# A change to a kernel

A Trainium2 kernel in raw Bass. Each change is traced through the code before it is run; then its result is given, and at the end why.

## The inputs

From the reference program:

~~~python
D_MODEL = 2048
BATCH = 1
SEQ = 256
DEPTH = 2
MIX_WIDTH = D_MODEL
SWA_WIDTH = MIX_WIDTH // 2
DN_WIDTH = MIX_WIDTH - SWA_WIDTH
HEAD_DIM = 64
N_Q_HEADS = SWA_WIDTH // HEAD_DIM
KV_GROUP = 8
N_KV_HEADS = N_Q_HEADS // KV_GROUP
WINDOW = 128
BLOCK = 128
ROPE_THETA = 10000.0
DN_HEAD_DIM = 128
DN_HEADS = DN_WIDTH // DN_HEAD_DIM
CONV_WIDTH = 4
CHUNK = 64
N_EXPERTS = 16
N_GROUPS = 4
EXPERTS_PER_GROUP = N_EXPERTS // N_GROUPS
TOP_K = 2
D_EXPERT = D_MODEL // 4
ALPHA = (2 * DEPTH) ** 0.25
BETA_INIT = (8 * DEPTH) ** -0.25
LN_EPS = 1e-5
RMS_EPS = 1e-6
SWA_KV_DIM = N_KV_HEADS * HEAD_DIM
DN_QKV_DIM = 3 * DN_WIDTH
PROJ_SIZES = (SWA_WIDTH, SWA_KV_DIM, SWA_KV_DIM, DN_QKV_DIM, DN_WIDTH, DN_HEADS, DN_HEADS)
PROJ_DIM = sum(PROJ_SIZES)
kernel_name = "hymba_swa_sink_gdn_grouped_moe_deepnorm"
_drawn_inputs = setup_inputs
def setup_inputs(seed: int = 0) -> dict:
    key = jax.random.key(seed)
    ks = jax.random.split(key, 20)
    f32 = jnp.float32
    def nrm(k, shape, scale):
        return jax.random.normal(k, shape, f32) * scale
    x = nrm(ks[0], (BATCH, SEQ, D_MODEL), 1.0)
    positions = jnp.broadcast_to(jnp.arange(SEQ, dtype=jnp.int32), (BATCH, SEQ))
    w_in = nrm(ks[1], (DEPTH, D_MODEL, PROJ_DIM), D_MODEL ** -0.5)
    attn_sinks = nrm(ks[2], (DEPTH, N_Q_HEADS), 0.5)
    conv_w = nrm(ks[3], (DEPTH, CONV_WIDTH, DN_QKV_DIM), CONV_WIDTH ** -0.5)
    a_log = jnp.log(jax.random.uniform(ks[4], (DEPTH, DN_HEADS), f32, 1.0, 16.0))
    dt = jnp.exp(jax.random.uniform(ks[5], (DEPTH, DN_HEADS), f32, math.log(1e-3), math.log(1e-1)))
    dt_bias = dt + jnp.log(-jnp.expm1(-dt))
    dn_norm_w = 1.0 + nrm(ks[6], (DEPTH, DN_HEAD_DIM), 0.02)
    w_out = nrm(ks[7], (DEPTH, MIX_WIDTH, D_MODEL), MIX_WIDTH ** -0.5 * BETA_INIT)
    ln1_g = 1.0 + nrm(ks[8], (DEPTH, D_MODEL), 0.02)
    ln1_b = nrm(ks[9], (DEPTH, D_MODEL), 0.02)
    router_w = nrm(ks[10], (D_MODEL, N_EXPERTS), D_MODEL ** -0.5)
    router_bias = nrm(ks[11], (N_EXPERTS,), 0.01)
    w_gate = nrm(ks[12], (DEPTH, N_EXPERTS, D_MODEL, D_EXPERT), D_MODEL ** -0.5)
    w_up = nrm(ks[13], (DEPTH, N_EXPERTS, D_MODEL, D_EXPERT), D_MODEL ** -0.5)
    w_down = nrm(ks[14], (DEPTH, N_EXPERTS, D_EXPERT, D_MODEL), D_EXPERT ** -0.5 * BETA_INIT)
    ln2_g = 1.0 + nrm(ks[15], (DEPTH, D_MODEL), 0.02)
    ln2_b = nrm(ks[16], (DEPTH, D_MODEL), 0.02)
    return {"x": x, "positions": positions, "w_in": w_in, "attn_sinks": attn_sinks,
            "conv_w": conv_w, "a_log": a_log, "dt_bias": dt_bias, "dn_norm_w": dn_norm_w,
            "w_out": w_out, "ln1_g": ln1_g, "ln1_b": ln1_b, "router_w": router_w,
            "router_bias": router_bias, "w_gate": w_gate, "w_up": w_up, "w_down": w_down,
            "ln2_g": ln2_g, "ln2_b": ln2_b}
def setup_inputs(seed=0):
    import zlib
    import numpy as np
    out = dict(_drawn_inputs(seed))
    spreads = {}
    factors = {'attn_sinks': 4.108, 'dn_norm_w': 3.969}
    for name, (base, spread) in spreads.items():
        noise = np.random.default_rng([zlib.crc32(name.encode()), seed]).standard_normal(out[name].shape)
        drawn = base * np.exp(spread * noise) if base else spread * noise
        out[name] = jnp.asarray(drawn.astype(out[name].dtype))
    for name, factor in factors.items():
        out[name] = (out[name] * factor).astype(out[name].dtype)
    return out
~~~

## The kernel

This version passes the check below. Parts that the changes do not touch are left out, as marked.

~~~python
from contextlib import ExitStack
import numpy as np
import concourse.bass as bass
from concourse import mybir
F32 = mybir.dt.float32
I32 = mybir.dt.int32
ACT = mybir.ActivationFunctionType
ALU = mybir.AluOpType
AX = mybir.AxisListType
P = 128
WINDOW = 128
HEAD_DIM = 64
ROPE_THETA = 10000.0
LN_EPS = 1e-5
RMS_EPS = 1e-6
N_GROUPS = 4
SLOTS = 64
RING = 6
SIN_LIMIT = 3.1415925
class Signal:
    def __init__(self, sem, per):
        self.sem, self.per = sem, per
    def at(self, turn, n):
        return turn * self.per + n
class Steps:
    def __init__(self, eng, counted, turn):
        self.eng, self.counted, self.turn, self.n = eng, counted, turn, 0
    def do(self, ins):
        self.n += 1
        return ins.then_inc(self.counted.sem, 1)
    def sync(self):
        self.eng.wait_ge(self.counted.sem, self.counted.at(self.turn, self.n))
    def link(self, ins):
        self.do(ins)
        self.sync()
    def close(self):
        if self.counted.per != self.n:
            raise ValueError(f"{self.counted.sem.name} takes {self.n} steps a turn, not {self.counted.per}")
def bc(ap, axis, n):
    ap = ap.unsqueeze(axis)
    shape = list(ap.shape)
    shape[axis] = n
    return ap.to_broadcast(shape)
def trunk(nc, x_in, positions, w_in, attn_sinks, conv_w, a_log, dt_bias, dn_norm_w, w_out, ln1_g, ln1_b,
          router_w, router_bias, w_gate, w_up, w_down, ln2_g, ln2_b, out):
    depth, D, proj_dim = w_in.shape
    T = x_in.shape[1]
    NT = T // P
    KC = D // P
    n_q = attn_sinks.shape[1]
    q_dim = n_q * HEAD_DIM
# ... lines 52 to 56 left out
    n_exp = router_w.shape[1]
    F = w_gate.shape[3]
    FC = F // P
    EPG = n_exp // N_GROUPS
    EXTRA = 2 * T // SLOTS
    TURNS = n_exp + EXTRA
    ALPHA = float((2 * depth) ** 0.25)
    HALF = n_dn // 2
    PANEL = 512
    PIECE = 4 * PANEL
# ... lines 67 to 71 left out
    IN_PANELS = [("q", 0), ("q", PANEL), ("kv", off_kv)]
    IN_PANELS += [("dn", off_dn + which * dn_dim + half * PANEL) for half in range(2) for which in range(3)]
    IN_PANELS += [("z", off_z), ("z", off_z + PANEL)]
    N_IN = len(IN_PANELS)
    N_OUT = D // PANEL
    MIX_PIECES = 4 * (N_IN + N_OUT)
    EXP_PIECES = 12
    assert MIX_PIECES % RING == 0 and EXP_PIECES % RING == 0
    MIX_USES, EXP_USES = MIX_PIECES // RING, EXP_PIECES // RING
    LEVELS = P.bit_length() - 1
    N_FLAGS = 3 * n_exp
    ctx = ExitStack()
    with ctx:
        def sb(name, shape, dt=F32):
            return ctx.enter_context(nc.sbuf_tensor(name, shape, dt))
        def signal(name, per):
            return Signal(ctx.enter_context(nc.semaphore(name)), per)
        ring = sb("ring", [P, RING, PIECE])
        x_nat = sb("x_nat", [P, NT, D])
        xT = sb("xT", [P, KC, T])
        mix_acc = sb("mix_acc", [P, KC * T])
        mixT = mix_acc[:, :].rearrange("p (c t) -> p c t", c=KC)
        acc = mix_acc[:, :].rearrange("p (t d) -> p t d", t=NT)
        region_a = sb("region_a", [P, 6144])
        probs = region_a[:, :].rearrange("p (h k) -> p h k", h=n_q)
        def dn_mat(i):
            return region_a[:, i * 1024:(i + 1) * 1024].rearrange("p (t h c) -> p t h c", t=NT, h=HALF)
# ... lines 99 to 103 left out
        act_t = region_a[:, 4096:4352]
# ... lines 105 to 107 left out
        pick_gated = region_a[:, 4992:5248].rearrange("p (t s) -> p t s", t=NT)
        region_b = sb("region_b", [P, 6144])
        qkv_t = region_b[:, :].rearrange("p (f w h t) -> p f w h t", f=2, w=3, h=HALF)
        ln_par = region_b[:, 0:2 * D].rearrange("p (g d) -> p g d", g=2)
        region_c = sb("region_c", [P, NT * q_dim])
        q_rot = region_c[:, :].rearrange("p (t n) -> p t n", t=NT)
        z_act = q_rot
        region_d = sb("region_d", [P, NT * q_dim])
        q_t = region_d[:, :].rearrange("p (c t) -> p c t", t=T)
        o_nat = region_d[:, :].rearrange("p (t n) -> p t n", t=NT)
        k_rot = sb("k_rot", [P, NT, n_kv, 2, HEAD_DIM])
        v_nat = sb("v_nat", [P, NT, n_kv * HEAD_DIM])
        k_t = sb("k_t", [P, n_kv, T])
        v_rot = sb("v_rot", [P, 2 * PANEL])
        rot_a = v_rot[:, 0:PANEL]
        rot_b = v_rot[:, PANEL:2 * PANEL]
        conv_y = sb("conv_y", [P, 2, PANEL])
        square = sb("square", [P, 2, PANEL])
        prob_t = sb("prob_t", [P, 4, 3 * P])
        v_beta = v_rot[:, :].rearrange("p (t h c) -> p t h c", t=NT, h=HALF)
        k_in = conv_y[:, 0, :].rearrange("p (h c) -> p h c", h=HALF)
        k_out = conv_y[:, 1, :].rearrange("p (h c) -> p h c", h=HALF)
        v_new = square[:, :, :].rearrange("p t (h c) -> p t h c", h=HALF)
        def w_t(h):
            return prob_t[:, h // 2, (h % 2) * P:(h % 2 + 1) * P]
        def state(h):
            return prob_t[:, 2 + h // 2, (h % 2) * P:(h % 2 + 1) * P]
        ident = sb("ident", [P, P])
# ... lines 136 to 142 left out
        before = sb("before", [P, EPG, EPG])
# ... lines 144 to 193 left out
        bank = [ctx.enter_context(nc.psum_tensor(f"bank{i}", [P, PANEL], F32)) for i in range(8)]
# ... lines 195 to 198 left out
        rope_dve = signal("rope_dve", 0)
        dve_setup = signal("dve_setup", 0)
        ring_free = signal("ring_free", 0)
        landed = [signal(f"landed{i}", 0) for i in range(RING)]
        layer_open = signal("layer_open", 1)
        small_loaded = signal("small_loaded", 96)
        taps_done = signal("taps_done", 1)
# ... lines 206 to 259 left out
        o_ready = signal("o_ready", 2)
# ... lines 261 to 263 left out
        to_done = signal("to_done", 4)
# ... lines 265 to 270 left out
        logit_done = signal("logit_done", 1)
# ... lines 272 to 279 left out
        gather_done = signal("gather_done", 2)
        gather_read = signal("gather_read", 2)
        pick_ready = signal("pick_ready", 1)
        gateup_done = signal("gateup_done", 2)
        gate_read = signal("gate_read", 1)
        up_read = signal("up_read", 1)
        scat_put = signal("scat_put", 8)
        scat_added = signal("scat_added", 8)
        scat_t_done = signal("scat_t_done", 1)
        scat_ready = signal("scat_ready", 1)
        fold_done = signal("fold_done", 1)
        silu_ready = signal("silu_ready", 1)
# ... lines 292 to 297 left out
        w_gate_v = w_gate.rearrange("l e (k p) f -> (l e) p k f", p=P)
        w_up_v = w_up.rearrange("l e (k p) f -> (l e) p k f", p=P)
        w_down_v = w_down.rearrange("l e (f p) d -> (l e) p f d", p=P)
        def piece(n):
            return ring[:, n % RING, :].rearrange("p (k n) -> p k n", k=4)
        block = ctx.enter_context(nc.Block())
        @block.gpsimd
        def _(pool):
            s = Steps(pool, pool_steps, 0)
            def select(ap, op, fill, base, pattern):
                s.link(pool.affine_select(out=ap, in_=ap, compare_op=op, fill=fill, base=base,
                                          pattern=pattern, channel_multiplier=1))
            s.do(pool.memset(ones[:, :], 1.0))
            s.do(pool.memset(ident[:, :], 0.0))
            s.do(pool.memset(tri[:, :], 0.0))
            s.do(pool.memset(tri_strict[:, :], 0.0))
            s.do(pool.memset(level_mask[:, :, :], 0.0))
            s.do(pool.memset(win_mask[:, :], -1e30))
            s.do(pool.memset(fold[:, :], 0.0))
            s.do(pool.memset(before[:, :, :], 0.0))
            s.do(pool.memset(flag_off[:, :], 0.0))
            s.do(pool.memset(turns[:, :], 0))
            s.do(pool.memset(turns_f[:, :], 0.0))
            s.do(pool.memset(eps_dn[:, 0:1], float(dk * RMS_EPS)))
            s.do(pool.memset(eps_dn[:, 1:2], RMS_EPS))
            s.do(pool.memset(eps_dn[:, 2:3], LN_EPS))
            for i in range(HEAD_DIM // 2):
                f = np.float32(1.0) / np.power(np.float32(ROPE_THETA), np.float32(2 * i / HEAD_DIM))
                s.do(pool.memset(inv_freq[:, i:i + 1], float(f)))
            s.sync()
            select(ident[:, :], ALU.not_equal, 1.0, 0, [[-1, P]])
            select(tri[:, :], ALU.is_gt, 1.0, 0, [[-1, P]])
            select(tri_strict[:, :], ALU.is_ge, 1.0, 0, [[-1, P]])
            select(fold[:, :], ALU.not_equal, 1.0, 0, [[-1, SLOTS]])
            select(fold[:, :], ALU.not_equal, 1.0, -SLOTS, [[-1, SLOTS]])
            for j in (0, 2):
                own = win_mask[:, j * P:(j + 1) * P]
                s.link(pool.affine_select(out=own, in_=own, compare_op=ALU.is_gt, fill=0.0, base=0,
                                          pattern=[[1, P]], channel_multiplier=-1))
            select(win_mask[:, P:2 * P], ALU.is_ge, 0.0, 0, [[-1, P]])
            for lev in range(LEVELS):
                b = 1 << lev
                m = level_mask[:, lev, :].rearrange("p (n j i) -> p n j i", j=2, i=b)[:, :, 0, :]
                nb = P // (2 * b)
                s.link(pool.memset(m, -1.0))
                s.link(pool.affine_select(out=m, in_=m, compare_op=ALU.is_ge, fill=0.0, base=-b,
                                          pattern=[[-2 * b, nb], [0, b]], channel_multiplier=1))
                s.link(pool.affine_select(out=m, in_=m, compare_op=ALU.is_ge, fill=0.0, base=2 * b - 1,
                                          pattern=[[2 * b, nb], [0, b]], channel_multiplier=-1))
            s.link(pool.affine_select(out=before[:, :, :], in_=before[:, :, :], compare_op=ALU.is_ge, fill=1.0,
                                      base=0, pattern=[[-1, EPG], [1, EPG]], channel_multiplier=0))
            for tau in range(3):
                s.do(pool.memset(flag_off[:, tau * n_exp:(tau + 1) * n_exp], float(SLOTS * (tau + 1))))
            s.link(pool.iota(iota_i[:, 0:N_FLAGS], pattern=[[0, 3], [1, n_exp]], base=0, channel_multiplier=0))
            s.link(pool.tensor_copy(flag_exp[:, :], iota_i[:, 0:N_FLAGS]))
            s.link(pool.iota(iota_i[:, 0:EXTRA], pattern=[[1, EXTRA]], base=1, channel_multiplier=0))
            s.link(pool.tensor_copy(extra_id[:, :], iota_i[:, 0:EXTRA]))
            s.link(pool.iota(iota_i[:, :], pattern=[[0, 2], [1, SLOTS]], base=0, channel_multiplier=0))
            pool.tensor_copy(slot_id[:, :], iota_i[:, :]).then_inc(consts.sem, 1)
        @block.sync
        def _(sp):
# ... lines 359 to 363 left out
            sp.dma_start(b_rout[:, :], router_bias.partition_broadcast(P)).then_inc(once_loaded.sem, 16)
            sp.wait_ge(consts.sem, 1)
            def load(n, first, src):
                sp.wait_ge(ring_free.sem, first + (n + 1))
                dst = piece(n)
                if src.shape[-1] != PANEL and len(src.shape) == 3:
                    dst = dst[:, :, 0:src.shape[-1]]
                if len(src.shape) == 2:
                    dst = ring[:, n % RING, :]
                sp.dma_start(dst, src).then_inc(landed[n % RING].sem, 16)
            def expert(first, le):
                for j in range(8):
                    w = (w_gate_v, w_up_v)[j // 4]
                    load(j, first, w[bass.ds(le, 1), :, 4 * (j % 4):4 * (j % 4) + 4, :].rearrange("a p k f -> (a p) k f"))
                for f in range(FC):
                    load(8 + f, first, w_down_v[bass.ds(le, 1), :, f, :].rearrange("a p d -> (a p) d"))
            with sp.Fori(0, depth) as l:
                turns0 = sp.value_load(turns[0:1, bass.ds(l, 1)], min_val=0, max_val=depth * TURNS)
                first = sp.snap(l * MIX_PIECES + turns0 * EXP_PIECES)
                def row(a):
                    return a[bass.ds(l, 1)].rearrange("a n -> (a n)").partition_broadcast(P)
                n = 0
                for i, (kind, c0) in enumerate(IN_PANELS):
# ... lines 387 to 391 left out
                    if i == 0:
# ... lines 393 to 397 left out
                        for dst, src in ((sinks, attn_sinks), (a_log_b, a_log), (dt_b, dt_bias), (dn_w, dn_norm_w)):
                            sp.dma_start(dst[:, :], row(src)).then_inc(small_loaded.sem, 16)
                for i in range(N_OUT):
                    for j in range(4):
                        load(n, first, w_out_v[bass.ds(l, 1), :, 4 * j:4 * j + 4, i * PANEL:(i + 1) * PANEL]
                             .rearrange("a p k n -> (a p) k n"))
                        n += 1
                    if i == 0:
                        sp.wait_ge(o_ready.sem, o_ready.at(l, 2))
                        sp.dma_start(ln_par[:, 0, :], row(ln1_g)).then_inc(ln1_loaded.sem, 16)
                        sp.dma_start(ln_par[:, 1, :], row(ln1_b)).then_inc(ln1_loaded.sem, 16)
                first_e = sp.snap(l * MIX_PIECES + turns0 * EXP_PIECES + MIX_PIECES)
                expert(first_e, l * n_exp)
                sp.wait_ge(ln_done.sem, ln_done.at(l, 2))
                sp.dma_start(ln_par[:, 0, :], row(ln2_g)).then_inc(ln2_loaded.sem, 16)
                sp.dma_start(ln_par[:, 1, :], row(ln2_b)).then_inc(ln2_loaded.sem, 16)
                with sp.Fori(1, n_exp) as e:
                    expert(first_e + e * EXP_PIECES, l * n_exp + e)
# ... lines 416 to 427 left out
        def _(pe):
            pe.wait_ge(consts.sem, 1)
            def transposes(g, src, dst):
                for j in range(4):
                    last = pe.transpose(dst[:, j * P:(j + 1) * P], src(j), ident[:, :])
                return last
            def turn_x(l, rnd):
                for g in range(8):
                    t, c = g // 4, 4 * (g % 4)
                    transposes(g, lambda j: x_nat[:, t, (c + j) * P:(c + j + 1) * P], bank[g])\
                        .then_inc(xt_done.sem, 1)
            with pe.Fori(0, depth) as l:
                pe.wait_ge(layer_open.sem, l + 1)
                turns0 = pe.value_load(turns[0:1, bass.ds(l, 1)], min_val=0, max_val=depth * TURNS)
                uses = pe.snap(l * MIX_USES + turns0 * EXP_USES)
                def arrived(n, before_):
                    pe.wait_ge(landed[n % RING].sem, (before_ + (n // RING + 1)) * 16)
                turn_x(l, 0)
                pe.wait_ge(xt_act.sem, xt_act.at(l, 4))
                pe.wait_ge(xt_dve.sem, xt_dve.at(l, 4))
                def panel(i):
# ... lines 449 to 459 left out
                    for j in range(4):
                        arrived(4 * i + j, uses)
                        w = piece(4 * i + j)
                        for kk in range(4):
                            k = 4 * j + kk
                            if kind == "dn":
                                for c in range(4):
# ... lines 467 to 470 left out
                                    if k == c == 0:
                                        m.then_inc(ring_free.sem, owed)
                                    if k == KC - 1 and c == 1:
                                        m.then_inc(proj_done.sem, 1)
                            else:
                                for t in range(NT):
                                    m = pe.matmul(b[t][:, 0:width], lhs[:, k, t * P:(t + 1) * P],
                                                  w[:, kk, 0:width], start=(k == 0), stop=(k == KC - 1))
                                    if k == t == 0:
                                        m.then_inc(ring_free.sem, owed)
                                    if k == KC - 1 and t == 0:
                                        m.then_inc(proj_done.sem, 1)
# ... lines 483 to 522 left out
                def square_sums(half):
                    for u in range(4):
                        n = 4 * half + u
                        pe.wait_ge(square_ready.sem, square_ready.at(l, n + 1))
                        if u >= 2:
                            pe.wait_ge(norm_sqrt.sem, norm_sqrt.at(l, n - 1))
                        pe.matmul(bank[4 + u % 2][:, :], ones[:, :], square[:, n % 2, :], start=True, stop=True)\
                            .then_inc(ss_done.sem, 1)
# ... lines 531 to 639 left out
                for half in range(2):
                    for t in range(NT):
                        n = 2 * half + t
                        pe.wait_ge(dn_out.sem, dn_out.at(l, n + 1))
                        if half == 0 and t == 0:
                            pe.wait_ge(o_ready.sem, o_ready.at(l, 2))
                        transposes(0, lambda j: o_nat[:, t, (half * HALF + j) * P:(half * HALF + j + 1) * P],
                                   bank[4 + n]).then_inc(to_done.sem, 1)
                pe.wait_ge(to_read.sem, to_read.at(l, 4))
                for i in range(N_IN, N_IN + N_OUT):
# ... lines 650 to 654 left out
                for t in range(NT):
                    for k in range(KC):
                        m = pe.matmul(bank[4][:, t * n_exp:(t + 1) * n_exp], xT[:, k, t * P:(t + 1) * P],
                                      w_rout[:, k, :], start=(k == 0), stop=(k == KC - 1))
                m.then_inc(logit_done.sem, 1)
                pe.wait_ge(member_ready.sem, member_ready.at(l, 1))
                member = r[:, 4]
# ... lines 662 to 668 left out
                turns1 = pe.value_load(turns[0:1, bass.ds(l + 1, 1)], min_val=1, max_val=depth * TURNS)
                def gather():
                    for c in range(KC):
                        o = bank[c // 8][:, (c % 8) * SLOTS:(c % 8 + 1) * SLOTS]
                        for t in range(NT):
                            m = pe.matmul(o, x_nat[:, t, c * P:(c + 1) * P], pick[:, t, :],
                                          start=(t == 0), stop=(t == NT - 1))
                        if c % 8 == 7:
                            m.then_inc(gather_done.sem, 1)
                SCAT_BANKS = [0, 1, 4, 5, 6, 7, 0, 1]
                def scatter(i):
                    for n in range(8):
                        t, c = n // 4, n % 4
                        if n >= 6:
                            pe.wait_ge(scat_added.sem, scat_added.at(i + l, n - 5))
                        pe.matmul(bank[SCAT_BANKS[n]][:, :], scat[:, t, :], y_part[:, c * PANEL:(c + 1) * PANEL],
                                  start=True, stop=True).then_inc(scat_put.sem, 1)
                pe.wait_ge(pick_ready.sem, turns0 + (l + 1))
                gather()
                with pe.Fori(turns0, turns1) as i:
                    uses_e = pe.snap((l + 1) * MIX_USES + i * EXP_USES)
                    pe.wait_ge(gather_read.sem, (i + l) * 2 + 2)
                    for w in range(2):
                        for j in range(4):
                            n = 4 * w + j
                            arrived(n, uses_e)
                            for kk in range(4):
                                k = 4 * j + kk
                                side = k % 2
                                m = pe.matmul(bank[2 + w][side * SLOTS:(side + 1) * SLOTS, :], xg_t[:, k, :],
                                              piece(n)[:, kk, :], start=(k < 2), stop=(k >= KC - 2))
                                if k == 0:
                                    m.then_inc(ring_free.sem, 2 - w)
                            m.then_inc(*((ring_free.sem, 1) if j < 3 else (gateup_done.sem, 1)))
                    pe.wait_ge(scat_ready.sem, i + (l + 1))
                    pe.wait_ge(y_ready.sem, (i + (l + 1)) * 4)
                    scatter(i)
                    pe.wait_ge(up_read.sem, i + 1)
                    pe.transpose(bank[3][:, 0:P], pick_gated[:, 0, :], ident[:, :]).then_inc(ring_free.sem, 1)
                    pe.transpose(bank[3][:, P:2 * P], pick_gated[:, 1, :], ident[:, :]).then_inc(scat_t_done.sem, 1)
                    pe.wait_ge(gate_read.sem, i + 1)
                    for w, part in enumerate((gate_part, up_part)):
                        for f in range(FC):
                            m = pe.matmul(bank[2][:, (w * FC + f) * SLOTS:(w * FC + f + 1) * SLOTS],
                                          part[:, f * P:(f + 1) * P], fold[:, :], start=True, stop=True)
                    m.then_inc(fold_done.sem, 1)
                    pe.wait_ge(pick_ready.sem, i + (l + 2))
                    pe.wait_ge(scat_added.sem, scat_added.at(i + l, 8))
                    gather()
                    pe.wait_ge(hid_ready.sem, i + 1)
                    for pair in range(2):
                        for c in range(4):
                            for side in range(2):
                                f = 2 * pair + side
                                if c == 0:
                                    arrived(8 + f, uses_e)
                                m = pe.matmul(bank[4 + c][side * SLOTS:(side + 1) * SLOTS, :], hid_t[:, f, :],
                                              ring[:, (8 + f) % RING, c * PANEL:(c + 1) * PANEL],
                                              start=(pair == 0), stop=(pair == 1))
                                if pair == 1 and c == side == 0:
                                    m.then_inc(ring_free.sem, 2)
                            if pair == 1:
                                m.then_inc(down_done.sem, 1)
                pe.wait_ge(scat_ready.sem, turns1 + (l + 1))
                pe.wait_ge(y_ready.sem, (turns1 + (l + 1)) * 4)
                pe.wait_ge(gather_read.sem, (turns1 + l) * 2 + 2)
                scatter(turns1)
        @block.scalar
        def _(act):
            act.wait_ge(consts.sem, 1)
# ... lines 739 to 741 left out
            with act.Fori(0, depth) as l:
                act.wait_ge(layer_open.sem, l + 1)
                s = Steps(act, act_steps, l)
                def read_x(rnd):
                    for g in range(0, 8, 2):
                        t, c = g // 4, 4 * (g % 4)
                        act.wait_ge(xt_done.sem, xt_done.at(l, 8 * rnd + g + 1))
                        act.activation(xT[:, c:c + 4, t * P:(t + 1) * P],
                                       bank[g][:, :].rearrange("p (c t) -> p c t", c=4), ACT.Copy)\
                            .then_inc(xt_act.sem, 1)
# ... lines 752 to 767 left out
                def silu(n):
                    p, b = n // 2, n % 2
                    half, w = p // 3, p % 3
                    act.wait_ge(conv_ready.sem, conv_ready.at(l, n + 1))
                    act.activation(qkv_t[:, half, w, 2 * b:2 * b + 2, :].rearrange("p h t -> p (h t)"),
                                   conv_y[:, n % 2, :], ACT.Silu).then_inc(silu_done.sem, 1)
# ... lines 774 to 851 left out
                for n in range(4):
                    half, t = n // 2, n % 2
                    act.wait_ge(to_done.sem, to_done.at(l, n + 1))
                    c = q_dim // P + half * HALF
                    act.activation(mixT[:, c:c + HALF, t * P:(t + 1) * P],
                                   bank[4 + n][:, :].rearrange("p (c t) -> p c t", c=4), ACT.Copy)\
                        .then_inc(to_read.sem, 1)
                def layer_norm(rnd, src):
                    for t in range(NT):
                        n = 2 * rnd + t
                        act.wait_ge(res_ready.sem, res_ready.at(l, rnd + 1))
                        act.activation(ln_s[:, 0, t:t + 1], mean_var[:, t, 1:2], ACT.Sqrt, bias=eps_dn[:, 2:3])\
                            .then_inc(ln_sqrt.sem, 1)
                    for t in range(NT):
                        n = 2 * rnd + t
                        act.wait_ge(ln_fac.sem, ln_fac.at(l, n + 1))
                        act.activation(src[:, t, :], src[:, t, :], ACT.Identity, bias=ln_s[:, 2, t:t + 1],
                                       scale=ln_s[:, 1, t:t + 1]).then_inc(ln_norm.sem, 1)
                layer_norm(0, x_nat)
                act.wait_ge(ln_done.sem, ln_done.at(l, 2))
                read_x(1)
                act.wait_ge(logit_done.sem, logit_done.at(l, 1))
                act.activation(r[:, 0].rearrange("p t e -> p (t e)"), bank[4][:, 0:NT * n_exp], ACT.Exp, scale=-1.0)\
                    .then_inc(logit_exp.sem, 1)
                act.wait_ge(moe_open.sem, l + 1)
                turns0 = act.value_load(turns[0:1, bass.ds(l, 1)], min_val=0, max_val=depth * TURNS)
                turns1 = act.value_load(turns[0:1, bass.ds(l + 1, 1)], min_val=1, max_val=depth * TURNS)
                def gather_out(n):
                    for b in range(2):
                        act.wait_ge(gather_done.sem, n * 2 + (b + 1))
                        act.activation(xg_t[:, 8 * b:8 * b + 8, :].rearrange("p c s -> p (c s)"), bank[b][:, :],
                                       ACT.Copy).then_inc(gather_read.sem, 1)
                gather_out(turns0 + l)
                with act.Fori(turns0, turns1) as i:
                    act.wait_ge(gateup_done.sem, i * 2 + 1)
                    act.activation(gate_part, bank[2][:, :], ACT.Copy).then_inc(gate_read.sem, 1)
                    act.wait_ge(scat_t_done.sem, i + 1)
                    act.activation(scat[:, :, :].rearrange("p t c -> p (t c)"), bank[3][:, 0:NT * P], ACT.Copy)\
                        .then_inc(scat_ready.sem, 1)
                    act.wait_ge(fold_done.sem, i + 1)
                    act.activation(act_t, bank[2][:, 0:FC * SLOTS], ACT.Silu).then_inc(silu_ready.sem, 1)
                    gather_out(i + (l + 1))
                    for c in range(4):
                        act.wait_ge(down_done.sem, i * 4 + (c + 1))
                        act.activation(y_part[:, c * PANEL:(c + 1) * PANEL], bank[4 + c][:, :], ACT.Copy)\
# ... lines 897 to 900 left out
        def _(dve):
# ... lines 902 to 919 left out
                s.link(ts(ang[:, j], ang[:, j], SIN_LIMIT, -SIN_LIMIT, ALU.min, ALU.max))
            dve.sem_inc(rope_dve.sem, 1)
            dve.wait_ge(rope_act.sem, 2)
            dve.sem_inc(ring_free.sem, RING - 2)
            dve.sem_inc(layer_open.sem, 1)
            with dve.Fori(0, depth) as l:
                dve.wait_ge(layer_open.sem, l + 1)
                s = Steps(dve, dve_steps, l)
                def read_x(rnd):
                    for g in range(1, 8, 2):
                        t, c = g // 4, 4 * (g % 4)
                        dve.wait_ge(xt_done.sem, xt_done.at(l, 8 * rnd + g + 1))
                        dve.tensor_copy(xT[:, c:c + 4, t * P:(t + 1) * P],
                                        bank[g][:, :].rearrange("p (c t) -> p c t", c=4)).then_inc(xt_dve.sem, 1)
# ... lines 934 to 1025 left out
                def normalise(half):
                    for u in range(4):
                        n = 4 * half + u
                        w, b = u // 2, u % 2
                        dve.wait_ge(norm_sqrt.sem, norm_sqrt.at(l, n + 1))
                        ra = (rot_a, rot_b)[n % 2]
                        s.link(dve.reciprocal(ra[:, :], ra[:, :]))
                        v = qkv_t[:, half, w, 2 * b:2 * b + 2, :].rearrange("p h t -> p (h t)")
                        tt(v, v, ra[:, :], ALU.mult).then_inc(normed.sem, 1)
# ... lines 1035 to 1069 left out
                def heads(ap, half):
                    return ap[:, half * HALF:(half + 1) * HALF]
                def spread(half, t):
                    s.do(tt(decay[:, t], bc(tri[:, :], 1, HALF), bc(heads(g_nat[:, t, :], half), 2, P), ALU.mult))
                    tt(l_t[:, t], bc(ident[:, :], 1, HALF), bc(heads(beta[:, t, :], half), 2, P), ALU.mult)\
                        .then_inc(spread_ready.sem, 1)
# ... lines 1076 to 1180 left out
                def ranks(values, n, m, out_ap):
                    mine, other = bc(values, 3, m), bc(values, 2, m)
                    ca, cb = cmp_a[:, 0:n], cmp_b[:, 0:n]
                    s.do(tt(ca, other, mine, ALU.is_gt))
                    s.link(tt(cb, other, mine, ALU.is_equal))
                    s.link(tt(cb, cb, bc(before[:, :, :], 1, n), ALU.mult))
                    s.link(tt(ca, ca, cb, ALU.add))
                    s.link(dve.tensor_reduce(out_ap, ca, AX.X, ALU.add))
                def grouped(ap):
                    return ap.rearrange("p t (g e) -> p (t g) e", e=EPG)
# ... lines 1191 to 1241 left out
                s.do(dve.tensor_copy(turns_f[:, 0:1], ext[:, 2, 0:1]))
                dve.memset(scat[:, :, :], 0.0).then_inc(scat_ready.sem, 1)
                dve.memset(y_part, 0.0).then_inc(y_ready.sem, 4)
                s.link(dve.tensor_copy(turns[:, bass.ds(l + 1, 1)], ext[:, 2, 0:1]))
# ... lines 1246 to 1249 left out
                n_turns = dve.value_load(turn_n[0:1, 0:1], min_val=n_exp, max_val=TURNS - 1)
                def pick_tokens(col):
                    for t in range(NT):
                        m = ts(pick[:, t, :], slot_id[:, 0:SLOTS], slot_of[:, t, bass.ds(col, 1)], None, ALU.is_equal)
                    return m
                def pick_gates(col):
                    for t in range(NT):
                        m = ts(pick_gated[:, t, :], slot_id[:, :], slot_of[:, t, bass.ds(col, 1)],
                               gate_of[:, t, bass.ds(col, 1)], ALU.is_equal, ALU.mult)
                    return m
                def add_scattered(i):
                    for n in range(8):
                        t, c = n // 4, n % 4
                        dve.wait_ge(scat_put.sem, scat_put.at(i + l, n + 1))
                        a = acc[:, t, c * PANEL:(c + 1) * PANEL]
                        tt(a, bank[[0, 1, 4, 5, 6, 7, 0, 1][n]][:, :], a, ALU.add).then_inc(scat_added.sem, 1)
                pick_gates(0)
                pick_tokens(0).then_inc(pick_ready.sem, 1)
                with dve.Fori(0, n_turns) as turn:
                    i = dve.snap(turns0 + turn)
                    dve.wait_ge(gateup_done.sem, i * 2 + 2)
                    dve.tensor_copy(up_part, bank[3][:, :]).then_inc(up_read.sem, 1)
                    add_scattered(i)
                    dve.wait_ge(scat_t_done.sem, i + 1)
                    pick_gates(turn + 1)
                    pick_tokens(turn + 1).then_inc(pick_ready.sem, 1)
                    dve.wait_ge(fold_done.sem, i + 1)
                    dve.wait_ge(silu_ready.sem, i + 1)
                    tt(hid_t[:, :, :].rearrange("p f s -> p (f s)"), bank[2][:, FC * SLOTS:2 * FC * SLOTS], act_t,
                       ALU.mult).then_inc(hid_ready.sem, 1)
                add_scattered(turns1)
                dve.wait_ge(scat_added.sem, scat_added.at(turns1 + l, 8))
                layer_norm(1, acc, ln2_loaded)
                dve.wait_ge(ln_done.sem, ln_done.at(l, 4))
                dve.sem_inc(layer_open.sem, 1)
                s.close()
_INS = ["x", "positions", "w_in", "attn_sinks", "conv_w", "a_log", "dt_bias", "dn_norm_w", "w_out", "ln1_g",
        "ln1_b", "router_w", "router_bias", "w_gate", "w_up", "w_down", "ln2_g", "ln2_b"]
def kernel(**inputs):
# ... lines 1289 to 1294 left out
    for name in _INS:
        a = _np.ascontiguousarray(inputs[name])
        arrays[f"in_{name}_dram"] = a
        args.append(nc.dram_tensor(f"in_{name}_dram", a.shape, _mybir.dt.from_np(a.dtype), kind="ExternalInput").ap())
    shape = tuple(inputs["x"].shape)
    args.append(nc.dram_tensor("out_0_dram", shape, _mybir.dt.float32, kind="ExternalOutput").ap())
# ... lines 1301 to 1304 left out
~~~

## The check

Each version is built for the chip and then run in the instruction-level simulator with its race detector on. The run must end, and the outputs must be finite and agree with the reference within bounds. A version can fail by a data race, a semaphore race, a deadlock, NaN or inf, wrong values, a read of memory that it has not written, or a refusal by the build. The simulator fills memory that was never written with NaN and refuses most reads of bytes that still belong to an earlier tile. The race detector takes semaphore waits and drains, with what follows from them, as order. Queue order serves between TensorE's matmuls and transposes, except in the row-tile case below; on another engine it does not order a compute instruction's write after an earlier compute instruction's read, whatever the distance. It also counts as data races, when nothing orders them, two engines on one PSUM bank and 32-partition quadrant, reads included; two matmuls from different row tiles of one tiling mode into one bank and quadrant; and two Pool instructions in which different Q7 cores both read or both write the same 16 partitions, the cores being counted from each operand's start partition. A wait on an engine's compute instruction covers its earlier compute instructions. Most reads of SBUF or PSUM bytes last written under another tensor's name are refused, padding included.

## Change 1, to the kernel above

~~~diff
--- before.py
+++ after.py
@@ -76,8 +76,8 @@
     N_OUT = D // PANEL
     MIX_PIECES = 4 * (N_IN + N_OUT)
     EXP_PIECES = 12
-    assert MIX_PIECES % RING == 0 and EXP_PIECES % RING == 0
-    MIX_USES, EXP_USES = MIX_PIECES // RING, EXP_PIECES // RING
+    assert MIX_PIECES % RING == 0 and EXP_PIECES == 2 * RING
+    MIX_USES = MIX_PIECES // RING
     LEVELS = P.bit_length() - 1
     N_FLAGS = 3 * n_exp
     ctx = ExitStack()
@@ -88,7 +88,8 @@
             return Signal(ctx.enter_context(nc.semaphore(name)), per)
         ring = sb("ring", [P, RING, PIECE])
         x_nat = sb("x_nat", [P, NT, D])
-        xT = sb("xT", [P, KC, T])
+        x_t = sb("x_t", [P, KC * T])
+        xT = x_t[:, :].rearrange("p (c t) -> p c t", c=KC)
         mix_acc = sb("mix_acc", [P, KC * T])
         mixT = mix_acc[:, :].rearrange("p (c t) -> p c t", c=KC)
         acc = mix_acc[:, :].rearrange("p (t d) -> p t d", t=NT)
@@ -108,21 +109,23 @@
         pick_gated = region_a[:, 4992:5248].rearrange("p (t s) -> p t s", t=NT)
         region_b = sb("region_b", [P, 6144])
         qkv_t = region_b[:, :].rearrange("p (f w h t) -> p f w h t", f=2, w=3, h=HALF)
-        ln_par = region_b[:, 0:2 * D].rearrange("p (g d) -> p g d", g=2)
-        region_c = sb("region_c", [P, NT * q_dim])
+        region_cd = sb("region_cd", [P, 2 * NT * q_dim])
+        region_c = region_cd[:, 0:NT * q_dim]
         q_rot = region_c[:, :].rearrange("p (t n) -> p t n", t=NT)
         z_act = q_rot
-        region_d = sb("region_d", [P, NT * q_dim])
+        region_d = region_cd[:, NT * q_dim:]
         q_t = region_d[:, :].rearrange("p (c t) -> p c t", t=T)
         o_nat = region_d[:, :].rearrange("p (t n) -> p t n", t=NT)
+        ln_par = region_cd[:, 0:2 * D].rearrange("p (g d) -> p g d", g=2)
         k_rot = sb("k_rot", [P, NT, n_kv, 2, HEAD_DIM])
         v_nat = sb("v_nat", [P, NT, n_kv * HEAD_DIM])
         k_t = sb("k_t", [P, n_kv, T])
         v_rot = sb("v_rot", [P, 2 * PANEL])
         rot_a = v_rot[:, 0:PANEL]
         rot_b = v_rot[:, PANEL:2 * PANEL]
-        conv_y = sb("conv_y", [P, 2, PANEL])
-        square = sb("square", [P, 2, PANEL])
+        conv_sq = sb("conv_sq", [P, 4 * PANEL])
+        conv_y = conv_sq[:, 0:2 * PANEL].rearrange("p (a c) -> p a c", a=2)
+        square = conv_sq[:, 2 * PANEL:].rearrange("p (a c) -> p a c", a=2)
         prob_t = sb("prob_t", [P, 4, 3 * P])
         v_beta = v_rot[:, :].rearrange("p (t h c) -> p t h c", t=NT, h=HALF)
         k_in = conv_y[:, 0, :].rearrange("p (h c) -> p h c", h=HALF)
@@ -199,7 +202,7 @@
         rope_dve = signal("rope_dve", 0)
         dve_setup = signal("dve_setup", 0)
         ring_free = signal("ring_free", 0)
-        landed = [signal(f"landed{i}", 0) for i in range(RING)]
+        landed = [signal(f"landed{i}", 0) for i in range(2 * RING)]
         layer_open = signal("layer_open", 1)
         small_loaded = signal("small_loaded", 96)
         taps_done = signal("taps_done", 1)
@@ -280,6 +283,7 @@
         gather_done = signal("gather_done", 2)
         gather_read = signal("gather_read", 2)
         pick_ready = signal("pick_ready", 1)
+        gates_ready = signal("gates_ready", 1)
         gateup_done = signal("gateup_done", 2)
         gate_read = signal("gate_read", 1)
         up_read = signal("up_read", 1)
@@ -300,6 +304,9 @@
         w_down_v = w_down.rearrange("l e (f p) d -> (l e) p f d", p=P)
         def piece(n):
             return ring[:, n % RING, :].rearrange("p (k n) -> p k n", k=4)
+        exp_slot = [ring[:, n, :] for n in range(RING)]
+        exp_slot += [region_b[:, n * PIECE:(n + 1) * PIECE] for n in range(3)]
+        exp_slot += [conv_sq[:, :], x_t[:, 0:PIECE], x_t[:, PIECE:2 * PIECE]]
         block = ctx.enter_context(nc.Block())
         @block.gpsimd
         def _(pool):
@@ -364,19 +371,29 @@
             sp.dma_start(b_rout[:, :], router_bias.partition_broadcast(P)).then_inc(once_loaded.sem, 16)
             sp.wait_ge(consts.sem, 1)
             def load(n, first, src):
-                sp.wait_ge(ring_free.sem, first + (n + 1))
+                sp.wait_ge(ring_free.sem, first + (n + 1 if n < RING else n + 1 + RING))
                 dst = piece(n)
-                if src.shape[-1] != PANEL and len(src.shape) == 3:
+                if src.shape[-1] != PANEL:
                     dst = dst[:, :, 0:src.shape[-1]]
-                if len(src.shape) == 2:
-                    dst = ring[:, n % RING, :]
                 sp.dma_start(dst, src).then_inc(landed[n % RING].sem, 16)
-            def expert(first, le):
-                for j in range(8):
-                    w = (w_gate_v, w_up_v)[j // 4]
-                    load(j, first, w[bass.ds(le, 1), :, 4 * (j % 4):4 * (j % 4) + 4, :].rearrange("a p k f -> (a p) k f"))
-                for f in range(FC):
-                    load(8 + f, first, w_down_v[bass.ds(le, 1), :, f, :].rearrange("a p d -> (a p) d"))
+            def expert(first, le, l=None):
+                for j in range(EXP_PIECES):
+                    if l is None or j >= RING:
+                        sp.wait_ge(ring_free.sem, first + (j + 1))
+                    else:
+                        sp.wait_ge(ring_free.sem, first + (j + 1 + RING))
+                    if l is not None and j == RING:
+                        sp.wait_ge(o_ready.sem, o_ready.at(l, 2))
+                    if l is not None and j == EXP_PIECES - 2:
+                        sp.wait_ge(logit_done.sem, logit_done.at(l, 1))
+                    dst = exp_slot[j]
+                    if j < 8:
+                        w = (w_gate_v, w_up_v)[j // 4]
+                        dst = dst.rearrange("p (k n) -> p k n", k=4)
+                        src = w[bass.ds(le, 1), :, 4 * (j % 4):4 * (j % 4) + 4, :].rearrange("a p k f -> (a p) k f")
+                    else:
+                        src = w_down_v[bass.ds(le, 1), :, j - 8, :].rearrange("a p d -> (a p) d")
+                    sp.dma_start(dst, src).then_inc(landed[j].sem, 16)
             with sp.Fori(0, depth) as l:
                 turns0 = sp.value_load(turns[0:1, bass.ds(l, 1)], min_val=0, max_val=depth * TURNS)
                 first = sp.snap(l * MIX_PIECES + turns0 * EXP_PIECES)
@@ -402,12 +419,12 @@
                         load(n, first, w_out_v[bass.ds(l, 1), :, 4 * j:4 * j + 4, i * PANEL:(i + 1) * PANEL]
                              .rearrange("a p k n -> (a p) k n"))
                         n += 1
-                    if i == 0:
-                        sp.wait_ge(o_ready.sem, o_ready.at(l, 2))
+                    if i == 1:
+                        sp.wait_ge(to_done.sem, to_done.at(l, 4))
                         sp.dma_start(ln_par[:, 0, :], row(ln1_g)).then_inc(ln1_loaded.sem, 16)
                         sp.dma_start(ln_par[:, 1, :], row(ln1_b)).then_inc(ln1_loaded.sem, 16)
                 first_e = sp.snap(l * MIX_PIECES + turns0 * EXP_PIECES + MIX_PIECES)
-                expert(first_e, l * n_exp)
+                expert(first_e, l * n_exp, l)
                 sp.wait_ge(ln_done.sem, ln_done.at(l, 2))
                 sp.dma_start(ln_par[:, 0, :], row(ln2_g)).then_inc(ln2_loaded.sem, 16)
                 sp.dma_start(ln_par[:, 1, :], row(ln2_b)).then_inc(ln2_loaded.sem, 16)
@@ -439,7 +456,7 @@
             with pe.Fori(0, depth) as l:
                 pe.wait_ge(layer_open.sem, l + 1)
                 turns0 = pe.value_load(turns[0:1, bass.ds(l, 1)], min_val=0, max_val=depth * TURNS)
-                uses = pe.snap(l * MIX_USES + turns0 * EXP_USES)
+                uses = pe.snap(l * MIX_USES + turns0)
                 def arrived(n, before_):
                     pe.wait_ge(landed[n % RING].sem, (before_ + (n // RING + 1)) * 16)
                 turn_x(l, 0)
@@ -675,55 +692,64 @@
                                           start=(t == 0), stop=(t == NT - 1))
                         if c % 8 == 7:
                             m.then_inc(gather_done.sem, 1)
-                SCAT_BANKS = [0, 1, 4, 5, 6, 7, 0, 1]
-                def scatter(i):
+                SCAT_BANKS = [0, 1, 4, 5, 6, 7, 3, 4]
+                def scatter(i, last=False):
                     for n in range(8):
                         t, c = n // 4, n % 4
-                        if n >= 6:
-                            pe.wait_ge(scat_added.sem, scat_added.at(i + l, n - 5))
+                        if n == 6 and not last:
+                            pe.wait_ge(up_read.sem, i + 1)
+                        if n == 7:
+                            pe.wait_ge(scat_added.sem, scat_added.at(i + l, 3))
                         pe.matmul(bank[SCAT_BANKS[n]][:, :], scat[:, t, :], y_part[:, c * PANEL:(c + 1) * PANEL],
                                   start=True, stop=True).then_inc(scat_put.sem, 1)
                 pe.wait_ge(pick_ready.sem, turns0 + (l + 1))
                 gather()
                 with pe.Fori(turns0, turns1) as i:
-                    uses_e = pe.snap((l + 1) * MIX_USES + i * EXP_USES)
+                    uses_e = pe.snap((l + 1) * MIX_USES + i)
+                    def here(j):
+                        pe.wait_ge(landed[j].sem, ((uses_e if j < RING else i) + 1) * 16)
                     pe.wait_ge(gather_read.sem, (i + l) * 2 + 2)
                     for w in range(2):
+                        if w == 1:
+                            pe.wait_ge(scat_ready.sem, i + (l + 1))
                         for j in range(4):
                             n = 4 * w + j
-                            arrived(n, uses_e)
+                            here(n)
                             for kk in range(4):
                                 k = 4 * j + kk
                                 side = k % 2
                                 m = pe.matmul(bank[2 + w][side * SLOTS:(side + 1) * SLOTS, :], xg_t[:, k, :],
-                                              piece(n)[:, kk, :], start=(k < 2), stop=(k >= KC - 2))
+                                              exp_slot[n][:, kk * PANEL:(kk + 1) * PANEL], start=(k < 2), stop=(k >= KC - 2))
                                 if k == 0:
                                     m.then_inc(ring_free.sem, 2 - w)
                             m.then_inc(*((ring_free.sem, 1) if j < 3 else (gateup_done.sem, 1)))
-                    pe.wait_ge(scat_ready.sem, i + (l + 1))
                     pe.wait_ge(y_ready.sem, (i + (l + 1)) * 4)
                     scatter(i)
-                    pe.wait_ge(up_read.sem, i + 1)
-                    pe.transpose(bank[3][:, 0:P], pick_gated[:, 0, :], ident[:, :]).then_inc(ring_free.sem, 1)
-                    pe.transpose(bank[3][:, P:2 * P], pick_gated[:, 1, :], ident[:, :]).then_inc(scat_t_done.sem, 1)
                     pe.wait_ge(gate_read.sem, i + 1)
                     for w, part in enumerate((gate_part, up_part)):
                         for f in range(FC):
                             m = pe.matmul(bank[2][:, (w * FC + f) * SLOTS:(w * FC + f + 1) * SLOTS],
                                           part[:, f * P:(f + 1) * P], fold[:, :], start=True, stop=True)
+                            if w == f == 0:
+                                m.then_inc(ring_free.sem, 1)
                     m.then_inc(fold_done.sem, 1)
                     pe.wait_ge(pick_ready.sem, i + (l + 2))
+                    pe.wait_ge(scat_added.sem, scat_added.at(i + l, 2))
+                    gather()
+                    pe.wait_ge(gates_ready.sem, i + 1)
+                    pe.wait_ge(scat_added.sem, scat_added.at(i + l, 7))
+                    pe.transpose(bank[3][:, 0:P], pick_gated[:, 0, :], ident[:, :])
+                    pe.transpose(bank[3][:, P:2 * P], pick_gated[:, 1, :], ident[:, :]).then_inc(scat_t_done.sem, 1)
                     pe.wait_ge(scat_added.sem, scat_added.at(i + l, 8))
-                    gather()
                     pe.wait_ge(hid_ready.sem, i + 1)
                     for pair in range(2):
                         for c in range(4):
                             for side in range(2):
                                 f = 2 * pair + side
                                 if c == 0:
-                                    arrived(8 + f, uses_e)
+                                    here(8 + f)
                                 m = pe.matmul(bank[4 + c][side * SLOTS:(side + 1) * SLOTS, :], hid_t[:, f, :],
-                                              ring[:, (8 + f) % RING, c * PANEL:(c + 1) * PANEL],
+                                              exp_slot[8 + f][:, c * PANEL:(c + 1) * PANEL],
                                               start=(pair == 0), stop=(pair == 1))
                                 if pair == 1 and c == side == 0:
                                     m.then_inc(ring_free.sem, 2)
@@ -732,7 +758,7 @@
                 pe.wait_ge(scat_ready.sem, turns1 + (l + 1))
                 pe.wait_ge(y_ready.sem, (turns1 + (l + 1)) * 4)
                 pe.wait_ge(gather_read.sem, (turns1 + l) * 2 + 2)
-                scatter(turns1)
+                scatter(turns1, last=True)
         @block.scalar
         def _(act):
             act.wait_ge(consts.sem, 1)
@@ -885,12 +911,12 @@
                 with act.Fori(turns0, turns1) as i:
                     act.wait_ge(gateup_done.sem, i * 2 + 1)
                     act.activation(gate_part, bank[2][:, :], ACT.Copy).then_inc(gate_read.sem, 1)
+                    act.wait_ge(fold_done.sem, i + 1)
+                    act.activation(act_t, bank[2][:, 0:FC * SLOTS], ACT.Silu).then_inc(silu_ready.sem, 1)
+                    gather_out(i + (l + 1))
                     act.wait_ge(scat_t_done.sem, i + 1)
                     act.activation(scat[:, :, :].rearrange("p t c -> p (t c)"), bank[3][:, 0:NT * P], ACT.Copy)\
                         .then_inc(scat_ready.sem, 1)
-                    act.wait_ge(fold_done.sem, i + 1)
-                    act.activation(act_t, bank[2][:, 0:FC * SLOTS], ACT.Silu).then_inc(silu_ready.sem, 1)
-                    gather_out(i + (l + 1))
                     for c in range(4):
                         act.wait_ge(down_done.sem, i * 4 + (c + 1))
                         act.activation(y_part[:, c * PANEL:(c + 1) * PANEL], bank[4 + c][:, :], ACT.Copy)\
@@ -920,7 +946,7 @@
                 s.link(ts(ang[:, j], ang[:, j], SIN_LIMIT, -SIN_LIMIT, ALU.min, ALU.max))
             dve.sem_inc(rope_dve.sem, 1)
             dve.wait_ge(rope_act.sem, 2)
-            dve.sem_inc(ring_free.sem, RING - 2)
+            dve.sem_inc(ring_free.sem, 2 * RING - 2)
             dve.sem_inc(layer_open.sem, 1)
             with dve.Fori(0, depth) as l:
                 dve.wait_ge(layer_open.sem, l + 1)
@@ -1262,17 +1288,16 @@
                         t, c = n // 4, n % 4
                         dve.wait_ge(scat_put.sem, scat_put.at(i + l, n + 1))
                         a = acc[:, t, c * PANEL:(c + 1) * PANEL]
-                        tt(a, bank[[0, 1, 4, 5, 6, 7, 0, 1][n]][:, :], a, ALU.add).then_inc(scat_added.sem, 1)
-                pick_gates(0)
+                        tt(a, bank[[0, 1, 4, 5, 6, 7, 3, 4][n]][:, :], a, ALU.add).then_inc(scat_added.sem, 1)
                 pick_tokens(0).then_inc(pick_ready.sem, 1)
                 with dve.Fori(0, n_turns) as turn:
                     i = dve.snap(turns0 + turn)
+                    dve.wait_ge(gather_done.sem, (i + l) * 2 + 2)
+                    pick_tokens(turn + 1).then_inc(pick_ready.sem, 1)
+                    pick_gates(turn).then_inc(gates_ready.sem, 1)
                     dve.wait_ge(gateup_done.sem, i * 2 + 2)
                     dve.tensor_copy(up_part, bank[3][:, :]).then_inc(up_read.sem, 1)
                     add_scattered(i)
-                    dve.wait_ge(scat_t_done.sem, i + 1)
-                    pick_gates(turn + 1)
-                    pick_tokens(turn + 1).then_inc(pick_ready.sem, 1)
                     dve.wait_ge(fold_done.sem, i + 1)
                     dve.wait_ge(silu_ready.sem, i + 1)
                     tt(hid_t[:, :, :].rearrange("p f s -> p (f s)"), bank[2][:, FC * SLOTS:2 * FC * SLOTS], act_t,
~~~

### Trace

1. The hunks, in order.
- `EXP_USES` dropped; assert `EXP_PIECES == 2 * RING`.
- `xT` becomes a view of `x_t`. `region_c` and `region_d` merge into `region_cd`, and `ln_par` moves there. `conv_y` and `square` merge into `conv_sq`.
- `landed` grows to 12 semaphores; new `gates_ready`.
- `exp_slot`: ring 0-5, `region_b` 6-8, `conv_sq` 9, `x_t` 10-11.
- SP: new `ring_free` thresholds; `expert` waits on `o_ready` and `logit_done`; the ln1 load moves to `i == 1` behind `to_done`.
- PE: `uses`, `here`; scatter banks end in 3, 4; the `pick_gated` transposes move behind `gather()`; one `ring_free` increment moves to the first fold matmul.
- ACT: the `scat` copy moves behind `gather_out`.
- DVE: initial `ring_free` is 10; `pick_tokens` and `pick_gates` move to the top of the turn; `dve.wait_ge(scat_t_done.sem, i + 1)` is removed.

2. Shapes and space. With `q_dim` = 1024 and NT = 2, `region_cd` has 4096 columns, exactly `2 * D`. PIECE = 2048: `region_b` (6144) holds three, `conv_sq` one, `x_t` (4096) two. The merges keep every size, so SBUF use does not grow. The assert holds: MIX_PIECES = 4·15 = 60, and 12 = 2·6. All slot DMAs write, and all matmuls read, under the same tensor name.

3. `ring_free` accounting. A turn adds 2 (pieces 10, 11 of the turn before), 1+1+1 (0-2), 1 (3), 1+1+1 (4-6), 1 at the first fold matmul (7), and 2 (8, 9): 12, in piece order. The `owed` values of `panel` are left out and unchanged. The old offset was 4+2 = 6 and the new one is 10+2 = 12, so count = 12 + pieces released.
- Mix load n < 6 waits `first + n + 1`: piece first+n−12 is released, which is slot n of the last turn. In layer 0, 10 ≥ 6 passes at once.
- Mix load n = 6 waits 13 in layer 0, so piece 0 is released. n = 59 waits 66, so piece 53 (slot 5) is released.
- First expert, j < 6, waits `first_e + j + 7`: j = 0 needs 67 (piece 54, slot 0), and j = 5 needs 72 (piece 59).
- Later experts wait `first + j + 1`: piece j of the turn before.
Every threshold names the former tenant of its slot.

4. Can those waits block? Value 72 arrives at the latest with `m.then_inc(ring_free.sem, 2 - w)` at k = 0 of the first turn. That matmul needs `here(0)` and `gather_read`, neither of which depends on pieces 4 onward. `logit_done` and `o_ready` are past by then. No cycle.

5. `landed` counts. Slots 0-5 get 10 loads per layer plus one per turn. Layer 0, turn 0 waits (10+0+1)·16 = 176, the eleventh load. Layer 1 starts from `uses` = 10 + turns0. Slots 6-11 get one load per turn, so the wait is (i+1)·16. Step 3 leaves one DMA in flight per semaphore, which is what the Trainium skill page "DMA: Bandwidth & Descriptors" asks for.

6. Do slots 6-11 overwrite live data? SP issues them after the j = 5 wait, which orders it behind PE's last read of piece 59. It also waits `o_ready.at(l, 2)` before j = 6, the wait that guarded `region_b` before. Slots 10-11 wait `logit_done`, raised by the last matmul reading `xT`. The readers of `qkv_t`, `conv_y` and `square` are partly left out. In the next layer, `read_x` writes `xT` after `xt_done`, a later PE instruction than the down matmuls. The printed lines show no gap.

7. `ln_par` over `z_act` and `o_nat`. `to_done.at(l, 4)` is raised by the last transpose reading `o_nat`, itself behind `dn_out.at(l, 4)`. The reader of `z_act` is left out. The ln2 load waits `ln_done.at(l, 2)`. Next-layer writes follow `layer_open`, which follows `ln_done.at(l, 4)`.

8. PSUM banks in a turn.
- Bank 3: the up matmuls wait `scat_ready` i+l+1, ACT's copy of the previous transposes. Scatter n = 6 waits `up_read` i+1. The transposes wait `scat_added.at(i + l, 7)`. The final scatter waits `scat_ready` turns1+l+1.
- Bank 4: n = 7 waits for add 3 (n = 2, bank 4). The down matmuls wait for add 8.
- Banks 0 and 1: scatter follows `gather_read`; `gather()` waits for add 2, and n = 0, 1 are now the only scatters there.
- Bank 2: fold waits `gate_read`. The `up_read` wait it needs for `up_part` sits in scatter n = 6, earlier on PE. DVE's read follows `silu_ready`.
Each pair has its wait.

9. `pick`. The gather for turn i is number i+l and ends at `gather_done` = (i+l)·2+2. DVE waits for exactly that before `pick_tokens(turn + 1)`. PE waits `pick_ready` i+l+2 before the next gather. Closed in both directions.

10. `scat`. ACT writes it after `scat_t_done` i+1, a PE instruction later than `scatter(i)`. The next scatter follows the `scat_ready` wait at w = 1.

11. `pick_gated`. The writer is DVE's `pick_gates(turn)`. The readers are `pe.transpose(bank[3][:, 0:P], pick_gated[:, 0, :], ...)` and its twin. Read after write is closed by `pe.wait_ge(gates_ready.sem, i + 1)`. Is the write of turn 1 ordered after the reads of turn 0? Layer 0, PE order in turn 0:
- fold, raising `fold_done` to 1;
- `gather()`, raising `gather_done` to 3 and then 4;
- the waits, then the two transposes, raising `scat_t_done` to 1.

DVE's waits between `pick_gates(0)` and `pick_gates(1)`:
- `gateup_done` 2, `scat_put` 1-8 and `fold_done` 1, all PE instructions before the gather;
- `silu_ready` 1, raised by ACT after `fold_done` 1 and before ACT's own `scat_t_done` wait;
- `gather_done` ≥ (1+0)·2+2 = 4.

The last is raised by the final gather matmul, which is issued before the transposes. A wait on a compute instruction covers its engine's earlier compute instructions, not its later ones. The line that covered these reads, `dve.wait_ge(scat_t_done.sem, i + 1)`, was removed. So DVE writes `pick_gated` for turn 1 with nothing ordering it against PE's turn-0 transposes of the same bytes. There are at least 16 turns per layer, so the pair always occurs.

12. Deadlock in the turn? PE needs `pick_ready` i+l+2 and `gates_ready` i+1, both raised at the top of DVE's turn i after a gather already done. `hid_ready` needs fold and silu, behind DVE's earlier waits of the turn. ACT's order of silu, gather_out, scat copy and y copies matches PE's order of producers. `gates_ready` has one incrementing engine. No cycle.

13. Weighing. Counts, slots, banks and space close in steps 2-10 and 12. The remaining fault is the write-after-read on `pick_gated` in step 11. No chain of waits orders it on any schedule, and it is met at the start of the second expert turn of layer 0. Wrong gates could follow from it, but the race detector should report the unordered pair first. The version is expected to fail with a data race.

Verdict before the run: it fails with a data race (chance of passing: 4 in 100).

### Result

The version failed with a data race.

~~~text
RaceCondition: Single-core race (core 0)
WRITE(region_a) without proper synchronization with prior op READ(region_a) which is PE instruction #1566, but this WRITE is only synchronized with PE instructions through #1565.
Prior Instruction I-3110 :  PE Matmult wait:S[scat_added]>=R[PE_tmp_3107] out=[dt.float32@bank3_set:[[512, 128], [1, 128]]] in=[dt.float32@ident_set:[[128, 128], [1, 128]], dt.float32@region_a_set+4992:[[6144, 128], [1, 128]]] start_tensor_calc=True stop_tensor_calc=True is_transpose=True tile_size=(128, 128) tile_position=(0, 0) 
Current Instruction I-5176 : DVE TensorScalarPtr out=[dt.float32@region_a_set+4992:[[6144, 128], [1, 128]]] in=[dt.float32@slot_id_set:[[128, 128], [1, 128]], dt.float32@slot_of_set:R[DVE_tmp_5179][[48, 128], [1, 1]], dt.float32@gate_of_set:R[DVE_tmp_5181][[48, 128], [1, 1]]] op0=AluOpType.is_equal reverse0=False op1=AluOpType.mult reverse1=False apply_transpose=False is_tensor_scalar_addr=False is_scalar_tensor_tensor=False is_tensor_tensor_scan=False negate_second_output=False 
~~~

## Trying a fix

Step 11 found this fault. PE #1566 is the first transpose of `pick_gated` (`region_a` column 4992); DVE I-5176 is `pick_gates`, covered only through #1565. A repair must order each write behind the previous turn's transposes: `scat_t_done` at i, after `pick_tokens`.

~~~diff
--- before.py
+++ after.py
@@ -1295,4 +1295,5 @@
                     dve.wait_ge(gather_done.sem, (i + l) * 2 + 2)
                     pick_tokens(turn + 1).then_inc(pick_ready.sem, 1)
+                    dve.wait_ge(scat_t_done.sem, i)
                     pick_gates(turn).then_inc(gates_ready.sem, 1)
                     dve.wait_ge(gateup_done.sem, i * 2 + 2)
~~~

Value i of `scat_t_done` comes from the second transpose of turn i-1, so both reads precede the write; turn 0 passes at zero. Those transposes need `gates_ready` at i and seven adds, all issued by DVE a turn earlier, so no cycle arises. The count runs on across layers. The remaining risk is a race hidden so far, such as a left-out reader of `conv_sq` or `region_cd`; the printed order shows none. Chance of passing: 86 in 100.

The patched version passed the check.

The run confirms that the wait closes the reported race, and it showed none hidden behind it on the paths run with these inputs; the patched version was not run on a chip. The patch cures the fault. `pick_gates` now waits for the transposes of the turn before. The VectorE work behind it already did, since the `gateup_done` wait names a later PE instruction, and `pick_tokens` stays early. Moving `pick_gates(turn)` alone below the `gateup_done` wait would also order it, untested.

## Why change 1 failed

The rule comes from the check: a wait on an engine's compute instruction covers its earlier compute instructions, not later ones. Before the change, a wait for the same turn's transposes stood ahead of the rewrite.

The Trainium skill page "Trainium Architecture — The Big Picture" calls unsynchronised access by two engines a real hazard. On a chip `scat` could take the next turn's gates; only timing, two `pick_tokens` instructions, separates the accesses (not run).

The trace in hindsight. Step 11 decided it, by listing what VectorE waits for and comparing each raising instruction's place on PE with the transposes.

Step 3 overstates with "Every threshold names the former tenant of its slot". For the first expert, j = 6 to 11 wait 67 to 72 in layer 0, which name mix pieces 54 to 59, not what slots 6 to 11 held; step 6 supplies their order.

Step 3 assumed the left-out `owed` values, and steps 6 and 7 rested on left-out readers of `qkv_t`, `conv_y`, `square` and `z_act`. The patched version keeps those lines and passed, which settles them for the simulator only. The trace named no second fault, and none showed.

To carry over. When a change reorders a pipelined loop and swaps the semaphore that guards a buffer's rewrite, find the instruction that raises the new semaphore. On the reading engine, if it is a compute instruction, check that it comes at or after the buffer's last read of the previous turn; otherwise, check that a chain of waits or drains orders it after that read.
